# Causal decay matrix of the SSD chunk scan: order and fill value of the mask relative to the exponential

A Trainium2 kernel in Tile, reviewed for correctness before it was run.

## The reference

~~~python
import math
import jax, jax.numpy as jnp
from jax import lax
import numpy as np
D_MODEL = 1024
BATCH = 1
SEQ = 2048
DEPTH = 1
DEC_BATCH = 1
DEC_SEQ = 32
PAST_LEN = 2048
CHUNK = 64
Q_BLOCK = 128
SB_HEADS = 8
SB_HEAD_DIM = 64
SB_WIDTH = SB_HEADS * SB_HEAD_DIM
SSM_HEADS = 8
SSM_HEAD_DIM = 64
SSM_WIDTH = SSM_HEADS * SSM_HEAD_DIM
SSM_GROUPS = 2
SSM_HEADS_PER_GROUP = SSM_HEADS // SSM_GROUPS
D_STATE = 128
CONV_WIDTH = 4
CONV_DIM = SSM_WIDTH + 2 * SSM_GROUPS * D_STATE
MIX_WIDTH = SB_WIDTH + SSM_WIDTH
D_FF = -(-8 * D_MODEL // (3 * 256)) * 256
N_MOD = 6
SPLITS = [SB_WIDTH, 2 * SB_WIDTH, 3 * SB_WIDTH, 3 * SB_WIDTH + SSM_WIDTH,
          3 * SB_WIDTH + SSM_WIDTH + CONV_DIM]
IN_DIM = 3 * SB_WIDTH + SSM_WIDTH + CONV_DIM + SSM_HEADS
EPS = 1e-6
kernel_name = "hybrid_stickbreak_ssd_adaln_stream_step"
def rms_norm(x, g):
    xf = x.astype(jnp.float32)
    y = xf * lax.rsqrt(jnp.mean(xf * xf, axis=-1, keepdims=True) + EPS)
    return (y * g.astype(jnp.float32)).astype(x.dtype)
def stick_breaking(q, k, v, q_start):
    tq, tk = q.shape[1], k.shape[1]
    z = jnp.einsum("bqhd,bkhd->bhqk", q, k).astype(jnp.float32) * (SB_HEAD_DIM ** -0.5)
    q_pos = q_start + jnp.arange(tq)
    k_pos = jnp.arange(tk)
    mask = k_pos[None, :] < q_pos[:, None]
    log_beta = jax.nn.log_sigmoid(z)
    log_1mb = jnp.where(mask, log_beta - z, 0.0)
    after = lax.cumsum(log_1mb, axis=3, reverse=True) - log_1mb
    w = jnp.where(mask, jnp.exp(log_beta + after), 0.0)
    return jnp.einsum("bhqk,bkhd->bqhd", w.astype(v.dtype), v)
def ssd_scan(x, dt, a, b_in, c_in, init_state, chunk):
    bsz, l = x.shape[0], x.shape[1]
    nc = l // chunk
    xc = x.reshape(bsz, nc, chunk, SSM_GROUPS, SSM_HEADS_PER_GROUP, SSM_HEAD_DIM)
    dtc = dt.reshape(bsz, nc, chunk, SSM_GROUPS, SSM_HEADS_PER_GROUP)
    bc = b_in.reshape(bsz, nc, chunk, SSM_GROUPS, D_STATE)
    cc = c_in.reshape(bsz, nc, chunk, SSM_GROUPS, D_STATE)
    acum = jnp.cumsum(dtc * a, axis=2)
    causal = jnp.tril(jnp.ones((chunk, chunk), dtype=bool))[:, :, None, None]
    seg = acum[:, :, :, None] - acum[:, :, None, :]
    decay = jnp.exp(jnp.where(causal, seg, -jnp.inf))
    cb = jnp.einsum("bctgn,bcsgn->bctsg", cc, bc).astype(jnp.float32)
    mix = cb[..., None] * decay * dtc[:, :, None]
    y_diag = jnp.einsum("bctsgj,bcsgjp->bctgjp", mix, xc)
    xw = xc * (jnp.exp(acum[:, :, -1:] - acum) * dtc)[..., None]
    chunk_states = jnp.einsum("bctgn,bctgjp->bcgjpn", bc, xw)
    chunk_decay = jnp.exp(acum[:, :, -1])
    def step(state, inp):
        st, dec = inp
        return state * dec[..., None, None] + st, state
    final, prev = lax.scan(step, init_state,
                           (jnp.moveaxis(chunk_states, 1, 0), jnp.moveaxis(chunk_decay, 1, 0)))
    prev = jnp.moveaxis(prev, 0, 1)
    y_off = jnp.einsum("bctgn,bcgjpn->bctgjp", cc, prev) * jnp.exp(acum)[..., None]
    y = (y_diag + y_off).reshape(bsz, l, SSM_GROUPS, SSM_HEADS_PER_GROUP, SSM_HEAD_DIM)
    return y, final
def ssd_mixer(z, xbc_raw, dt_raw, conv_past, ssm_past, conv_w, conv_b, dt_bias, a_log, d_skip, g_ssm_out):
    bsz, l = xbc_raw.shape[0], xbc_raw.shape[1]
    full = jnp.concatenate([conv_past.astype(xbc_raw.dtype), xbc_raw], axis=1)
    conv = conv_b
    for i in range(CONV_WIDTH):
        conv = conv + full[:, i:i + l] * conv_w[i]
    new_conv = full[:, l:]
    xbc = jax.nn.silu(conv)
    xs, bs, cs = jnp.split(xbc, [SSM_WIDTH, SSM_WIDTH + SSM_GROUPS * D_STATE], axis=-1)
    x = xs.reshape(bsz, l, SSM_GROUPS, SSM_HEADS_PER_GROUP, SSM_HEAD_DIM)
    b_in = bs.reshape(bsz, l, SSM_GROUPS, D_STATE)
    c_in = cs.reshape(bsz, l, SSM_GROUPS, D_STATE)
    dt = jax.nn.softplus(dt_raw.astype(jnp.float32) + dt_bias.astype(jnp.float32))
    dt = dt.reshape(bsz, l, SSM_GROUPS, SSM_HEADS_PER_GROUP)
    a = -jnp.exp(a_log.astype(jnp.float32)).reshape(SSM_GROUPS, SSM_HEADS_PER_GROUP)
    init = ssm_past.astype(jnp.float32).reshape(bsz, SSM_GROUPS, SSM_HEADS_PER_GROUP, SSM_HEAD_DIM, D_STATE)
    chunk = CHUNK if l % CHUNK == 0 else l
    y, final = ssd_scan(x, dt, a, b_in, c_in, init, chunk)
    y = y + d_skip.reshape(SSM_GROUPS, SSM_HEADS_PER_GROUP)[..., None] * x
    y = rms_norm(y.reshape(bsz, l, SSM_WIDTH) * jax.nn.silu(z), g_ssm_out)
    return y, new_conv, final.reshape(bsz, SSM_HEADS, SSM_HEAD_DIM, D_STATE)
def trunk_layer(x, c, k_past, v_past, conv_past, ssm_past,
                w_ada, b_ada, g_norm1, w_in, g_q, g_k, g_attn_out, conv_w, conv_b,
                dt_bias, a_log, d_skip, g_ssm_out, w_out, g_norm2, w_gate, w_up, w_down):
    bsz, l, _ = x.shape
    mod = (jax.nn.silu(c) @ w_ada + b_ada)[:, None, :]
    shift1, scale1, gate1, shift2, scale2, gate2 = jnp.split(mod, N_MOD, axis=-1)
    h = rms_norm(x, g_norm1) * (1 + scale1) + shift1
    q, k, v, z, xbc_raw, dt_raw = jnp.split(h @ w_in, SPLITS, axis=-1)
    q = rms_norm(q.reshape(bsz, l, SB_HEADS, SB_HEAD_DIM), g_q)
    k = rms_norm(k.reshape(bsz, l, SB_HEADS, SB_HEAD_DIM), g_k)
    v = v.reshape(bsz, l, SB_HEADS, SB_HEAD_DIM)
    if k_past is None:
        attn = jnp.concatenate(
            [stick_breaking(q[:, s:s + Q_BLOCK], k[:, :s + Q_BLOCK], v[:, :s + Q_BLOCK], s)
             for s in range(0, l, Q_BLOCK)], axis=1)
        conv_past = jnp.zeros((bsz, CONV_WIDTH - 1, CONV_DIM), xbc_raw.dtype)
        ssm_past = jnp.zeros((bsz, SSM_HEADS, SSM_HEAD_DIM, D_STATE), jnp.float32)
    else:
        k_all = jnp.concatenate([k_past, k], axis=1)
        v_all = jnp.concatenate([v_past, v], axis=1)
        attn = stick_breaking(q, k_all, v_all, k_past.shape[1])
    attn = rms_norm(attn.reshape(bsz, l, SB_WIDTH), g_attn_out)
    ssm, new_conv, new_ssm = ssd_mixer(z, xbc_raw, dt_raw, conv_past, ssm_past, conv_w, conv_b,
                                       dt_bias, a_log, d_skip, g_ssm_out)
    mixed = jnp.concatenate([attn.astype(ssm.dtype), ssm], axis=-1) @ w_out
    x = x + gate1 * mixed
    h2 = rms_norm(x, g_norm2) * (1 + scale2) + shift2
    ff = (jax.nn.silu(h2 @ w_gate) * (h2 @ w_up)) @ w_down
    x = x + gate2 * ff
    return x, k, v, new_conv, new_ssm
def setup_inputs(seed: int = 0) -> dict:
    key = jax.random.key(seed)
    ks = jax.random.split(key, 32)
    f32 = jnp.float32
    def nrm(k, shape, scale):
        return jax.random.normal(k, shape, f32) * scale
    dt0 = jnp.exp(jax.random.uniform(ks[16], (DEPTH, SSM_HEADS), f32, math.log(1e-3), math.log(1e-1)))
    return {
        "x_prompt": nrm(ks[0], (BATCH, SEQ, D_MODEL), 1.0),
        "x_sample": nrm(ks[1], (DEC_BATCH, DEC_SEQ, D_MODEL), 1.0),
        "cache_k": nrm(ks[2], (DEPTH, DEC_BATCH, PAST_LEN, SB_HEADS, SB_HEAD_DIM), 1.0),
        "cache_v": nrm(ks[3], (DEPTH, DEC_BATCH, PAST_LEN, SB_HEADS, SB_HEAD_DIM), 1.0),
        "state_conv": nrm(ks[4], (DEPTH, DEC_BATCH, CONV_WIDTH - 1, CONV_DIM), 1.0),
        "state_ssm": nrm(ks[5], (DEPTH, DEC_BATCH, SSM_HEADS, SSM_HEAD_DIM, D_STATE), 0.5),
        "c_prompt": nrm(ks[6], (BATCH, D_MODEL), 1.0),
        "c_sample": nrm(ks[7], (DEC_BATCH, D_MODEL), 1.0),
        "w_ada": nrm(ks[8], (DEPTH, D_MODEL, N_MOD * D_MODEL), D_MODEL ** -0.5),
        "b_ada": nrm(ks[9], (DEPTH, N_MOD * D_MODEL), 0.01),
        "g_norm1": 1.0 + nrm(ks[10], (DEPTH, D_MODEL), 0.02),
        "w_in": nrm(ks[11], (DEPTH, D_MODEL, IN_DIM), D_MODEL ** -0.5),
        "g_q": 1.0 + nrm(ks[12], (DEPTH, SB_HEAD_DIM), 0.02),
        "g_k": 1.0 + nrm(ks[13], (DEPTH, SB_HEAD_DIM), 0.02),
        "g_attn_out": 1.0 + nrm(ks[14], (DEPTH, SB_WIDTH), 0.02),
        "conv_w": nrm(ks[15], (DEPTH, CONV_WIDTH, CONV_DIM), CONV_WIDTH ** -0.5),
        "conv_b": nrm(ks[17], (DEPTH, CONV_DIM), 0.01),
        "dt_bias": dt0 + jnp.log(-jnp.expm1(-dt0)),
        "a_log": jnp.log(jax.random.uniform(ks[18], (DEPTH, SSM_HEADS), f32, 1.0, 16.0)),
        "d_skip": 1.0 + nrm(ks[19], (DEPTH, SSM_HEADS), 0.02),
        "g_ssm_out": 1.0 + nrm(ks[20], (DEPTH, SSM_WIDTH), 0.02),
        "w_out": nrm(ks[21], (DEPTH, MIX_WIDTH, D_MODEL), MIX_WIDTH ** -0.5),
        "g_norm2": 1.0 + nrm(ks[22], (DEPTH, D_MODEL), 0.02),
        "w_gate": nrm(ks[23], (DEPTH, D_MODEL, D_FF), D_MODEL ** -0.5),
        "w_up": nrm(ks[24], (DEPTH, D_MODEL, D_FF), D_MODEL ** -0.5),
        "w_down": nrm(ks[25], (DEPTH, D_FF, D_MODEL), D_FF ** -0.5),
    }
def reference(x_prompt, x_sample, cache_k, cache_v, state_conv, state_ssm, c_prompt, c_sample,
              w_ada, b_ada, g_norm1, w_in, g_q, g_k, g_attn_out, conv_w, conv_b,
              dt_bias, a_log, d_skip, g_ssm_out, w_out, g_norm2, w_gate, w_up, w_down):
    xp, xs = x_prompt, x_sample
    kp_l, vp_l, cp_l, sp_l, ks_l, vs_l, cs_l, ss_l = [], [], [], [], [], [], [], []
    for i in range(DEPTH):
        lw = (w_ada[i], b_ada[i], g_norm1[i], w_in[i], g_q[i], g_k[i], g_attn_out[i], conv_w[i], conv_b[i],
              dt_bias[i], a_log[i], d_skip[i], g_ssm_out[i], w_out[i], g_norm2[i], w_gate[i], w_up[i], w_down[i])
        xp, kp, vp, cp, sp = trunk_layer(xp, c_prompt, None, None, None, None, *lw)
        xs, ks_, vs_, cs_, ss_ = trunk_layer(xs, c_sample, cache_k[i], cache_v[i], state_conv[i], state_ssm[i], *lw)
        kp_l.append(kp); vp_l.append(vp); cp_l.append(cp); sp_l.append(sp)
        ks_l.append(ks_); vs_l.append(vs_); cs_l.append(cs_); ss_l.append(ss_)
    y_prompt = xp.astype(x_prompt.dtype)
    y_sample = xs.astype(x_sample.dtype)
    return (y_prompt, y_sample,
            jnp.stack(kp_l), jnp.stack(vp_l), jnp.stack(cp_l), jnp.stack(sp_l),
            jnp.stack(ks_l), jnp.stack(vs_l), jnp.stack(cs_l), jnp.stack(ss_l))
_drawn_inputs = setup_inputs
def setup_inputs(seed=0):
    import zlib
    import numpy as np
    out = dict(_drawn_inputs(seed))
    spreads = {}
    factors = {'b_ada': 3.435,
     'g_q': 8.0,
     'g_k': 2.83,
     'g_attn_out': 7.938,
     'conv_b': 4.12,
     'd_skip': 8.0,
     'g_ssm_out': 7.603,
     'g_norm2': 4.841}
    for name, (base, spread) in spreads.items():
        noise = np.random.default_rng([zlib.crc32(name.encode()), seed]).standard_normal(out[name].shape)
        drawn = base * np.exp(spread * noise) if base else spread * noise
        out[name] = __import__('jax').numpy.asarray(drawn.astype(out[name].dtype))
    for name, factor in factors.items():
        out[name] = (out[name] * factor).astype(out[name].dtype)
    return out
~~~

## The kernel before

This version produced NaN or inf:

~~~text
NonfiniteError: dt.float32@E_2825_set+1024:[[2048, 128], [1, 128]]_acted has 1832 nonfinite elements, 11.181640625%
~~~

Parts that the change does not touch are left out, as marked.

~~~python
from contextlib import ExitStack
import concourse.bass as bass
import concourse.tile as tile
from concourse import mybir
from concourse.masks import make_identity
F32 = mybir.dt.float32
F32R = mybir.dt.float32r
AF = mybir.ActivationFunctionType
ALU = mybir.AluOpType
AX = mybir.AxisListType
PSUM = bass.MemoryType.PSUM
DRAM = bass.MemoryType.DRAM
P = 128
D = 1024
KB = 8
SEQ = 2048
DEC = 32
PAST = 2048
NT = SEQ + DEC
NH = 8
DFF = 2816
NQ = 4
SQ = 1
EPS = 1e-6
WP = 2112
def body(tc, nc, I, O):
    V, A, G, PE = nc.vector, nc.scalar, nc.gpsimd, nc.tensor
    ctx = ExitStack()
    with ctx:
        cp = ctx.enter_context(tc.tile_pool(name="cp", bufs=1))
        dr = ctx.enter_context(tc.tile_pool(name="dr", bufs=1, space=DRAM))
        wp = ctx.enter_context(tc.tile_pool(name="wp", bufs=2))
        sm = ctx.enter_context(tc.tile_pool(name="sm", bufs=4))
        dpool = [None]
        rpool = [wp, 2]
        def dense_ps(name="d"):
            return dpool[0].tile([P, 512], F32, tag="d", name=name)
        def load(dst, src):
            nc.sync.dma_start(dst, src)
        def store(dst, src):
            nc.sync.dma_start(dst, src)
        def split(h, l, src, eng=None):
            A.activation(h, src, AF.Copy)
            (eng or V).tensor_tensor(l, src, h.bitcast(F32), op=ALU.subtract)
        wcfg = [[G], 0]
        def wsplit(h, l, src, n, engs):
            c = 0
            while c < n:
                e = n if n - c < 640 else c + 512
                wcfg[1] += 1
                split(h[:, c:e], l[:, c:e], src[:, c:e], engs[wcfg[1] % len(engs)])
                c = e
        def wtiles():
            r = rpool[0].tile([P, WP], F32, tag="wr", name="wr", bufs=rpool[1])
            h = wp.tile([P, WP], F32R, tag="wh", name="wh", bufs=3)
            l = wp.tile([P, WP], F32R, tag="wl", name="wl", bufs=3)
            return r, h, l
        def piece(parts, n, engs=None):
            r, h, l = wtiles()
            for view, src in parts:
                load(view(r), src)
            wsplit(h, l, r, n, engs or wcfg[0])
            return h, l
        class Pieces:
            def __init__(self, thunks, look=1):
                self.t, self.q, self.look = list(thunks), [], look
            def fill(self, n):
                while self.t and len(self.q) < n:
                    self.q.append(self.t.pop(0)())
            def get(self):
                self.fill(1)
                r = self.q.pop(0)
                self.fill(self.look)
                return r
        def opiece(k0, hf, g, pool=None):
            if pool is None:
                r, h, l = wtiles()
            else:
                r = rpool[0].tile([P, WP], F32, tag="wr", name="wr", bufs=rpool[1])
                h, l = (pool.tile([P, 2048], F32R, tag=t, name=t, bufs=1) for t in ("oh", "ol"))
            v = lambda t: t[:, :2048].rearrange("p (k c) -> p k c", k=4)
            load(v(r), I["w_out"][0, k0 * P:(k0 + 4) * P, hf * 512:(hf + 1) * 512].rearrange("(k p) c -> p k c", p=P))
            r, h, l = v(r), v(h), v(l)
            for k in range(4):
                A.activation(h[:, k, :], r[:, k, :], AF.Copy, scale=g[:, k:k + 1])
                V.scalar_tensor_tensor(l[:, k, :], r[:, k, :], g[:, k:k + 1], h[:, k, :].bitcast(F32), op0=ALU.mult, op1=ALU.subtract)
            return h, l
        def kpiece(w, c0, n=256, extra=None, engs=None):
            tot = n + (extra[1] - extra[0] if extra else 0)
            kv = lambda t: t[:, : KB * tot].rearrange("p (k c) -> p k c", k=KB)
            parts = [(lambda t: kv(t)[:, :, 0:n], w[:, c0:c0 + n].rearrange("(k p) c -> p k c", p=P))]
            if extra:
                parts.append((lambda t: kv(t)[:, :, n:tot], w[:, extra[0]:extra[1]].rearrange("(k p) c -> p k c", p=P)))
            h, l = piece(parts, KB * tot, engs)
            return kv(h), kv(l)
        def mm3(out, pairs):
            n = len(pairs)
            for i, (sh, sl, mh, ml) in enumerate(pairs):
                PE.matmul(out, lhsT=sh, rhs=mh, start=(i == 0), stop=False)
                PE.matmul(out, lhsT=sh, rhs=ml, start=False, stop=False)
                PE.matmul(out, lhsT=sl, rhs=mh, start=False, stop=(i == n - 1))
        def rstd(dst, src, scale, eps):
            w = src.shape[-1]
            p = src.shape[0]
            t = sm.tile([P, 8], F32, tag="rs", name="rs")
            V.tensor_scalar(t[:p, :w], src, scale, eps, op0=ALU.mult, op1=ALU.add)
            G.tensor_tensor(dst, t[:p, :w], mhalf[:p, :w], op=ALU.pow)
        ident = cp.tile([P, P], F32, name="ident")
        make_identity(nc, ident)
        mhalf = cp.tile([P, 8], F32, name="mhalf")
        G.memset(mhalf, -0.5)
        one1 = cp.tile([P, 1], F32, name="one1")
        G.memset(one1, 1.0)
        KT = dr.tile([2, 4, P, SEQ], F32, name="KT")
        QT = dr.tile([2, 4, P, SEQ], F32, name="QT")
        VS = dr.tile([SEQ, NH, 2, 64], F32, name="VS")
        KTs = dr.tile([PAST // P + 1, 2, 64, 4, 2, P], F32, name="KTs")
        QTs = dr.tile([2, 4, P, DEC], F32, name="QTs")
        VSs = dr.tile([PAST + DEC, NH, 2, 64], F32, name="VSs")
        mixT = dr.tile([2, 4, P, NT], F32, name="mixT")
        h2D = dr.tile([2, KB, P, NT], F32, name="h2D")
        x1D = dr.tile([NT, D], F32, name="x1D")
        accD = dr.tile([NQ, 8, 512], F32, name="accD")
        accDs = dr.tile([8, DEC], F32, name="accDs")
        modD = dr.tile([48, 2, P], F32, name="modD")
        oD = dr.tile([DEC, 512], F32, name="oD")
        cols = cp.tile([P, P], F32, name="cols")
        mods = cp.tile([P, 48, 2], F32, name="mods")
        A1 = cp.tile([P, KB, 2], F32, name="A1")
        A2 = cp.tile([P, KB, 2], F32, name="A2")
        rsS = cp.tile([P, 20], F32, name="rsS")
        gac, gsc = cols[:, 104:108], cols[:, 108:112]
        def zps(name="z"):
            return pz.tile([P, 512], F32, tag="z", name=name)
        def tps(name="t"):
            return pT.tile([P, 512], F32, tag="t", name=name)
        NA = 3
# ... lines 138 to 140 left out
        def scan_tiles(at_, na=NA):
            aT = [at_.tile([P, 2, 257], F32, tag="aT", name=f"aT{i}", bufs=na) for i in range(na)]
            d1 = [at_.tile([P, 2, 257], F32, tag="d1", name=f"d1_{i}", bufs=2) for i in range(2)]
# ... lines 144 to 146 left out
        def scan(at_, aT, z, n, dd, first, end, mask, ns=2):
# ... lines 148 to 150 left out
            b = at_.tile([P, 2, 256], F32, tag="b", name="b", bufs=nb)
# ... lines 152 to 155 left out
            if mask is not None:
                pat, np_ = mask
                for p0 in range(0, P, np_):
                    for t, fill in ((av, 1.0), (bv, 0.0)):
                        t = t[p0:p0 + np_]
                        G.affine_select(out=t, in_=t, pattern=pat, compare_op=ALU.is_gt, fill=fill, base=0, channel_multiplier=1)
            if first:
                V.memset(dd[:, :, 256:257], 1.0)
            Pt = at_.tile([P, 2, 257], F32, tag="P", name="Pt", bufs=2)
# ... lines 165 to 182 left out
        def attn(g, at_, pre):
# ... lines 184 to 186 left out
            def front(hd, kc):
                hp, r0 = hd // 2, (hd % 2) * 64
                if kc == top:
                    Q = at_.tile([P, 512], F32R, tag="Q", name="Q", bufs=2)
                    for i in range(2):
                        load(Q[i * 64:(i + 1) * 64].bitcast(F32), QT[i, hp, r0:r0 + 64, g * 512:(g + 1) * 512])
                    heads[hd] = [Q, po.tile([P, 512], F32, tag="o", name="o")]
                Q = heads[hd][0]
                K = at_.tile([P, 2, 256], F32R, tag="K", name="K", bufs=3)
# ... lines 196 to 198 left out
                Vt = at_.tile([P, 2, P], F32R, tag="V", name="Vt", bufs=3)
# ... lines 200 to 215 left out
            def back(hd, kc, ws, Vt):
# ... lines 217 to 220 left out
                for kb in (1, 0):
# ... lines 222 to 225 left out
                    hh = at_.tile([P, 512], F32R, tag="hh", name="hh", bufs=2)
                    ll = at_.tile([P, 512], F32R, tag="ll", name="ll", bufs=2)
# ... lines 228 to 236 left out
                if kc == 0:
                    hp = hd // 2
                    if hd % 2 == 0:
                        heads["a"] = at_.tile([P, 512], F32, tag="ao", name="ao", bufs=1)
                    ao = heads["a"]
                    tmp = at_.tile([P, 512], F32, tag="P", name="otmp", bufs=2)[0:64]
                    A.activation(tmp, o[64:128, :], AF.Copy)
                    V.tensor_tensor(ao[r0:r0 + 64, :], o[0:64, :], tmp, op=ALU.add)
                    if hd % 2 == 1:
# ... lines 246 to 248 left out
                        sq = at_.tile([P, 512], F32, tag="P", name="sq", bufs=2)
# ... lines 250 to 262 left out
        def attn_s(at_):
            aT, d1 = scan_tiles(at_, 2)
            Qz = []
            for hs in range(2):
                qz = at_.tile([P, 4, P], F32R, tag="qz", name="qz", bufs=2)
# ... lines 268 to 274 left out
            os_ = [po.tile([P, 512], F32, tag="o", name="os0"), zps("os1")]
            chunks = [(PAST, DEC)] + [(c * 256, 256) for c in range(7, -1, -1)]
            for ci, (c0, n) in enumerate(chunks):
                z = zps()
                zv = z.rearrange("p (a b) -> p a b", a=2)[:, :, :n]
                for hs in range(2):
                    Ks = at_.tile([P, 2, 4, 2, P], F32R, tag="Ks", name="Ks", bufs=2)
# ... lines 282 to 295 left out
                for kb, kn in kbs:
# ... lines 297 to 299 left out
                    hh = at_.tile([P, 256], F32R, tag="hh", name="hh", bufs=2)
                    ll = at_.tile([P, 256], F32R, tag="ll", name="ll", bufs=2)
                    split(hh[:kn, :256], ll[:kn, :256], t[:kn, :256])
                    Vs = at_.tile([P, D], F32R, tag="Vs", name="Vs", bufs=2)
# ... lines 304 to 309 left out
            for hs in range(2):
                for h4 in range(4):
                    tmp = at_.tile([P, 64], F32, tag="ot2", name="ot2", bufs=2)
# ... lines 313 to 318 left out
            ot = at_.tile([DEC, 512], F32, tag="P", name="ot", bufs=2)
# ... lines 320 to 325 left out
            sq = at_.tile([P, 4, DEC], F32, tag="P", name="sq", bufs=2)
# ... lines 327 to 333 left out
        def gate_row(pool, m, hf, s, bufs):
            gr = pool.tile([P, 512], F32, tag="gr", name="gr", bufs=bufs)
            load(gr.rearrange("p (m c) -> p m c", m=4), modD[m + hf * 4:m + hf * 4 + 4, s].unsqueeze(0).to_broadcast([P, 4, P]))
            return gr
        def wssm(fs):
            W = [opiece(4, 0, gsc), opiece(4, 1, gsc, fs)]
            grs = [[gate_row(fs, 16, hf, s, 4) for s in range(2)] for hf in range(2)]
            for g in range(NQ + 1):
                t0, n, s = (g * 512, 512, 0) if g < NQ else (SEQ, DEC, 1)
                xsrc = I["x_prompt"][0, t0:t0 + n] if s == 0 else I["x_sample"][0]
                for b, c, m in blocks(n):
                    sH, sL = (fs.tile([P, 4, P], F32R, tag=x, name=x, bufs=3) for x in ("sH", "sL"))
                    for i, t in enumerate((sH, sL)):
                        load(t[:, :, :m].bitcast(F32), mixT[i, :, :, t0 + c:t0 + c + m].rearrange("k p t -> p k t"))
                    xt = fs.tile([P, D], F32, tag="xt", name="xt", bufs=3)
                    load(xt[:m], xsrc[c:c + m])
                    cc = g * 4 + b
                    for hf in range(2):
# ... lines 352 to 355 left out
                        x1 = fs.tile([P, 512], F32, tag="x1", name="x1", bufs=2)
# ... lines 357 to 360 left out
        class Wout:
# ... lines 362 to 365 left out
            def tile(self, tag, name, dt=F32):
                nb = {"K": 3, "b": 5, "Q": 2, "P": 2, "hh": 2, "ll": 2, "aT": NA}[tag] if self.g < NQ else 2
                w = 514 if tag == "aT" else 512
                return self.at.tile([P, w], dt, tag=tag, name=name, bufs=nb)[:, :512]
            def x1_load(self, i):
                b, c, m = self.tb[i % len(self.tb)]
                hf = i // len(self.tb)
                t = self.tile("K" if i < 3 and self.g < NQ else "b", "x1")
                load(t[:m], x1D[self.t0 + c:self.t0 + c + m, hf * 512:(hf + 1) * 512])
                self.x1[hf, b] = t
            def gate(self, hf):
                t = self.tile("Q", "gr")
                load(t.rearrange("p (m c) -> p m c", m=4), modD[16 + hf * 4:20 + hf * 4, self.s].unsqueeze(0).to_broadcast([P, 4, P]))
                self.gr.append(t)
            def pre(self):
                self.pf = Pieces([lambda hf=hf: opiece(0, hf, gac) for hf in range(2)])
                self.pf.fill(1)
                self.x1, self.gr = {}, []
                self.gate(0)
# ... lines 385 to 387 left out
            def norm2(self, b, c, m):
# ... lines 389 to 392 left out
                rs = sm.tile([P, 1], F32, tag="rsd", name="rsd")
                rstd(rs[:m], ss[:m, 0:1], 1.0 / D, EPS)
                xn = [self.tile("aT", "xn") for _ in range(2)]
# ... lines 396 to 399 left out
                for hf in range(2):
# ... lines 401 to 405 left out
                    hx = v4(self.tile("P", "hx"))
# ... lines 407 to 413 left out
                    hl = [v4(self.tile(x, "hl", F32R)) for x in ("hh", "ll")]
# ... lines 415 to 418 left out
            def run(self):
# ... lines 420 to 424 left out
                ra = sm.tile([P, 4], F32, tag="ra", name="ra", bufs=2)
                V.tensor_reduce(ra[:m0, :nb], stat[:m0, :, :nb].rearrange("p h b -> p b h"), axis=AX.X, op=ALU.add)
                rstd(ra[:m0, :nb], ra[:m0, :nb], 1.0 / 512, EPS)
                self.ss = {b: sm.tile([P, 2], F32, tag="s2", name="s2", bufs=8) for b, _, _ in tb}
                yield 3000
                lag = []
                for hf in range(2):
                    wh, wl = self.pf.get()
                    for b, c, m in tb:
                        ps = self.psum()
                        mm3(ps[:m], [(mH[:, k, c:c + m], mL[:, k, c:c + m], wh[:, k, :], wl[:, k, :]) for k in range(4)])
                        tm = self.tile("P", "tm")
# ... lines 437 to 448 left out
        NP_ = DFF // 256
# ... lines 450 to 453 left out
        PW = Pieces([t for g in range(NQ) for i in range(NP_)
                     for t in (lambda i=i: kpiece(I["w_gate"][0], i * 256), lambda i=i: kpiece(I["w_up"][0], i * 256),
                               lambda i=i: down(i))])
        def load_h(g, fp, ex):
            hp, hw = (ex, 544) if g == NQ - 1 else (fp, 512)
            hT = [[hp.tile([P, hw], F32R, tag=f"h{i}{k}", name=f"h{i}{k}", bufs=1) for k in range(KB)] for i in range(2)]
# ... lines 460 to 463 left out
        def ffn(g, fp, late, hT):
# ... lines 465 to 469 left out
            ya = fp.tile([P, 4, D], F32, tag="ya", name="ya", bufs=1)
            yas = ex.tile([DEC, D], F32, name="yas") if last else None
# ... lines 472 to 478 left out
            def residual():
# ... lines 480 to 482 left out
                def fetch():
# ... lines 484 to 487 left out
                    xt = (ex or fp).tile([P, 512], F32, tag="xf", name="xf", bufs=nx)
# ... lines 489 to 505 left out
            for pi in range(NP_):
# ... lines 507 to 511 left out
                for j in range(2):
                    cs_ = slice(j * P, (j + 1) * P)
                    aH = fp.tile([P, 512], F32R, tag="aH", name="aH", bufs=4)
                    aL = fp.tile([P, 512], F32R, tag="aL", name="aL", bufs=4)
                    sH, sL = (ex.tile([P, DEC], F32R, tag=x, name=x, bufs=4) for x in ("asH", "asL")) if last else (None, None)
                    for n0, n in halves:
                        pg = dense_ps("pg")
                        mm3(pg[:, :n], [(gh[:, k, cs_], gl[:, k, cs_], hT[0][k][:, n0:n0 + n], hT[1][k][:, n0:n0 + n]) for k in range(KB)])
                        sg = fp.tile([P, 512], F32, tag="sg", name="sg", bufs=2)
# ... lines 521 to 538 left out
                for b, c, m, tt in tbs:
                    for hf in range(2):
# ... lines 541 to 549 left out
                        else:
                            yt = fp.tile([P, 512], F32, tag="sg", name="yt", bufs=2)
# ... lines 552 to 561 left out
        def part_s():
            with tc.tile_pool(name="ats", bufs=1) as at_:
                abuf[0] = 2
                yield from attn_s(at_)
            with tc.tile_pool(name="wos", bufs=1) as wo:
# ... lines 567 to 569 left out
        with ExitStack() as pa:
            ap = pa.enter_context(tc.tile_pool(name="ap", bufs=2))
            pr_ = ExitStack()
            rp = pr_.enter_context(tc.tile_pool(name="rp", bufs=1, side="right"))
            pm = pr_.enter_context(tc.tile_pool(name="pm", bufs=5, space=PSUM, side="right"))
            dpool[0] = ctx.enter_context(tc.tile_pool(name="pdA", bufs=3, space=PSUM))
            def mps(name="m"):
                return pm.tile([P, 512], F32, tag="m", name=name)
            kp = pa.enter_context(tc.tile_pool(name="kp", bufs=1))
            def load_a(dst, src):
                nc.scalar.dma_start(dst, src)
            rows = ap.tile([P, P], F32, tag="rows", name="rows", bufs=1)
            rowc = kp.tile([16, P], F32, name="rowc")
# ... lines 583 to 586 left out
            colc = kp.tile([P, 16], F32, name="colc")
# ... lines 588 to 590 left out
            cs = sm.tile([P, 16], F32, tag="cs", name="cs", bufs=1)
# ... lines 592 to 594 left out
            cpk = ap.tile([P, KB, 4], F32R, name="cpk", bufs=1)
            A.activation(cpk[:, :, 0:2], csv, AF.Copy)
            V.tensor_tensor(cpk[:, :, 2:4], csv, cpk[:, :, 0:2].bitcast(F32), op=ALU.subtract)
            sel = ap.tile([4, 2], F32, name="sel", bufs=1)
# ... lines 599 to 611 left out
            def ada(m0, m1):
# ... lines 613 to 619 left out
                for b in range(m0, m1, 2):
# ... lines 621 to 629 left out
                    mr = ap.tile([4, 256], F32, tag="mr", name="mr", bufs=3)
# ... lines 631 to 638 left out
            S0 = rp.tile([P, 512], F32, name="S0", bufs=1)
            Ss = rp.tile([P, 512], F32, name="Ss", bufs=1)
            def setup_state():
                r3 = ap.tile([P, D], F32, tag="t4", name="r3", bufs=4)
# ... lines 643 to 647 left out
                st = ap.tile([P, 4, P], F32, tag="t4", name="st", bufs=4)
# ... lines 649 to 654 left out
            def cache_prep():
                def get(b):
                    ct = ap.tile([P, 512], F32, tag="t2", name="ck", bufs=5)
                    load(ct, I["cache_k"][0, 0, b * P:(b + 1) * P].rearrange("t h d -> t (h d)"))
                    vt = ap.tile([P, 512], F32, tag="t2", name="cv", bufs=5)
# ... lines 660 to 663 left out
                for b in range(16):
# ... lines 665 to 668 left out
                    hl = ap.tile([P, 4, 2, P], F32R, tag="t4", name="khl", bufs=4)
                    split(hl[:, :, 0, :], hl[:, :, 1, :], ps.rearrange("p (h t) -> p h t", h=4))
                    vhl = ap.tile([P, 8, 2, 64], F32R, tag="t4", name="vhl", bufs=4)
# ... lines 672 to 688 left out
            def load_x(q, i):
                src, m, s, c = xblocks(q)[i]
                xt = ap.tile([P, D], F32, tag="x", name="xt", bufs=3)
                load(xt[:m], src)
                xl[q, i] = xt
            def norm_x(q, i):
# ... lines 695 to 698 left out
                ss = sm.tile([P, 1], F32, tag="ss", name="ss")
                jk = ap.tile([P, D], mybir.dt.bfloat16, tag="t2", name="jk", bufs=5)
                A.activation(jk[:m], xt[:m], AF.Square, accum_out=ss[:m])
                rs = sm.tile([P, 1], F32, tag="rsd", name="rsd")
# ... lines 703 to 705 left out
            def make_h(q, hH, hL):
                bl = xblocks(q)
                for i, (src, m, s, c) in enumerate(bl):
# ... lines 709 to 713 left out
                    for hf in range(2):
# ... lines 715 to 719 left out
                        hx = ap.tile([P, 4, P], F32, tag="t2", name="hx", bufs=5)
# ... lines 721 to 736 left out
            def flip():
# ... lines 738 to 746 left out
                if b == 3:
                    for j in range(2):
                        hl = ap.tile([P, 2, 512], F32R, tag="t4", name="qhl", bufs=4)
                        split(hl[:, 0], hl[:, 1], st["p"][j])
                        store(TT[:, pi * 2 + j, :, t0:t0 + 512].rearrange("a p t -> p a t"), hl.bitcast(F32))
                if b == 4:
                    hs = ap.tile([P, 2, 2 * DEC], F32R, tag="qhs", name="qhs", bufs=2)
# ... lines 754 to 762 left out
            def proj(q, hH, hL, xc, zs, dtr, part):
# ... lines 764 to 767 left out
                for pi in range(4) if part == "x" else ():
# ... lines 769 to 771 left out
                    for j in range(2):
                        blk = pi * 2 + j
                        raw = ap.tile([P, 515], F32, tag="t2", name="raw", bufs=5)
                        rawS = ap.tile([P, 35], F32, tag="rawS", name="rawS", bufs=2) if last else None
# ... lines 776 to 792 left out
                        for rw, n, dst in todo:
                            acc = ap.tile([P, 512], F32, tag="t2", name="acc", bufs=5)
                            sg = ap.tile([P, 512], F32, tag="t2", name="sg", bufs=5)
# ... lines 796 to 801 left out
                for pi in range(2) if part == "z" else ():
                    wh, wl = PF.get()
                    n = 264 if pi == 0 else 256
                    for b, c, m in tbs:
                        ps = tok_mm(hH, hL, c, m, wh, wl, n)
                        sg = ap.tile([P, 512], F32, tag="t2", name="sg", bufs=5)
# ... lines 808 to 814 left out
                for c0, gr, TT, TTs, outs in {"k": ((512, gk, KT, KTs, (O["k_prompt"], O["k_sample"])),),
                                              "q": ((0, gq, QT, QTs, None),)}.get(part, ()):
                    for pi in range(2):
                        wh, wl = PF.get()
                        kst = {"out": (TT, TTs, pi, t0)}
                        for b, c, m in tbs:
                            ps = tok_mm(hH, hL, c, m, wh, wl, 256)
                            sq = ap.tile([P, 256], F32, tag="sq", name="sq", bufs=2)
                            kn = ap.tile([P, 256], F32, tag="kn", name="kn", bufs=4)
# ... lines 824 to 826 left out
                            A.activation(sq[:m], ps[:m, :256], AF.Square)
                            s4 = sm.tile([P, 4], F32, tag="s4", name="s4")
                            V.tensor_reduce(s4[:m], sq[:m].rearrange("p (h d) -> p h d", h=4), axis=AX.X, op=ALU.add)
                            r4 = sm.tile([P, 4], F32, tag="r4", name="r4")
                            rstd(r4[:m], s4[:m], 1.0, 64 * EPS)
                            V.tensor_tensor(k4, k4, r4[:m].unsqueeze(2).to_broadcast([m, 4, 64]), op=ALU.mult)
                            if outs is not None:
                                dst = outs[0][0, 0, t0 + c:t0 + c + m] if b < 4 else outs[1][0, 0]
                                store(dst[:, pi * 4:pi * 4 + 4, :], kn[:m].rearrange("p (h d) -> p h d", h=4))
                            klag.append((kst, b, c, m, kn))
                            if len(klag) > 2:
                                flip()
                            yield 24 * 256 / 2.4
                for pi in range(2) if part == "v" else ():
                    wh, wl = PF.get()
                    for b, c, m in tbs:
                        ps = tok_mm(hH, hL, c, m, wh, wl, 256)
                        if klag:
                            flip()
                        kn = ap.tile([P, 256], F32, tag="kn", name="vn", bufs=4)
                        A.activation(kn[:m], ps[:m, :256], AF.Copy)
                        vhl = ap.tile([P, 4, 2, 64], F32R, tag="t4", name="vhl", bufs=4)
                        pv = ps[:m, :256].rearrange("p (h d) -> p h d", h=4)
                        split(vhl[:m, :, 0, :], vhl[:m, :, 1, :], pv)
                        if b < 4:
                            dst, sc = O["v_prompt"][0, 0, t0 + c:t0 + c + m], VS[t0 + c:t0 + c + m]
                        else:
                            dst, sc = O["v_sample"][0, 0], VSs[PAST:PAST + DEC]
                        store(dst[:, pi * 4:pi * 4 + 4, :], kn[:m].rearrange("p (h d) -> p h d", h=4))
                        store(sc[:, pi * 4:pi * 4 + 4].rearrange("t h a d -> t (h a d)"),
                              vhl[:m].bitcast(F32).rearrange("p h a d -> p (h a d)"))
                        yield 24 * 256 / 2.4
            def ssd(q, xc, zs, dtr, S, Sx):
                last = q == SQ
                nb = 5 if last else 4
                n8 = nb * 8
                def tl(nm, w=40):
                    return rp.tile([P, w], F32, tag=nm, name=nm, bufs=1)
                v, s_, u, w_, p_, dt, dA = (tl(x) for x in ("sv", "s_", "su", "sw", "sp", "sdt", "sdA"))
                f = lambda t: t[:, :n8]
                b3 = lambda t: t[:, :n8].rearrange("p (c j) -> p c j", j=8)
                bc = lambda r: r.unsqueeze(1).to_broadcast([P, nb, 8])
                V.tensor_tensor(b3(v), dtr[:, :nb, :], bc(dtb), op=ALU.add)
                A.activation(f(s_), f(v), AF.Abs)
                A.activation(f(s_), f(s_), AF.Sigmoid, scale=-1.0)
                V.tensor_scalar(f(u), f(s_), -1.0, 2.0, op0=ALU.mult, op1=ALU.add)
                V.reciprocal(f(u), f(u))
                V.tensor_tensor(f(u), f(u), f(s_), op=ALU.mult)
                V.tensor_tensor(f(w_), f(u), f(u), op=ALU.mult)
                V.tensor_scalar(f(p_), f(w_), 2.0 / 17, None, op0=ALU.mult)
                for i in range(7, 0, -1):
                    V.scalar_tensor_tensor(f(p_), f(p_), 2.0 / (2 * i + 1), f(w_), op0=ALU.add, op1=ALU.mult)
                V.scalar_tensor_tensor(f(p_), f(p_), 2.0, f(u), op0=ALU.add, op1=ALU.mult)
                V.scalar_tensor_tensor(f(dt), f(v), 0.0, f(p_), op0=ALU.max, op1=ALU.add)
                V.tensor_tensor(b3(dA), b3(dt), bc(aneg), op=ALU.mult)
                if last:
                    G.memset(dA[32:64, 32:40], 0.0)
                    G.memset(dA[64:128, 32:40], 0.0)
                ps = mps()
                PE.matmul(ps[:, 0:n8], lhsT=tri, rhs=f(dA), start=True, stop=True)
                PE.matmul(ps[:, 64:64 + n8], lhsT=ones, rhs=f(dA), start=True, stop=True)
                ac = rp.tile([P, 3, 40], F32, tag="ac", name="ac", bufs=1)
                acm = rp.tile([P, 40], F32, tag="acm", name="acm", bufs=1)
                V.tensor_copy(acm[:, :n8], ps[:, 0:n8])
                V.tensor_copy(ac[:, 0, :n8], ps[:, 0:n8])
                V.tensor_tensor(ac[:, 1, :n8], ps[:, 64:64 + n8], acm[:, :n8], op=ALU.subtract)
                V.tensor_copy(ac[:, 2, :n8], ps[:, 64:64 + n8])
                psT = mps()
                for c in range(4):
                    PE.matmul(psT[0:8, c * P:(c + 1) * P], lhsT=dA[:, c * 8:c * 8 + 8], rhs=tri, start=True, stop=True)
                at = rp.tile([8, 512], F32, tag="at", name="at", bufs=1)
                V.tensor_copy(at, psT[0:8, :])
                store(accD[q], at)
                if last:
                    psS = mps()
                    PE.matmul(psS[0:8, 0:DEC], lhsT=dA[0:32, 32:40], rhs=tri[0:32, 0:32], start=True, stop=True)
                    ats = rp.tile([8, DEC], F32, tag="ats", name="ats", bufs=1)
                    V.tensor_copy(ats, psS[0:8, 0:DEC])
                    store(accDs, ats)
                    Es = rp.tile([DEC, 8, DEC], F32, tag="Es", name="Es", bufs=1)
                    load(Es.rearrange("p j t -> p (j t)"), accDs.rearrange("j t -> (j t)").unsqueeze(0).to_broadcast([DEC, 256]))
                yield 2000
                A.activation(ac[:, :, :n8], ac[:, :, :n8], AF.Exp)
                V.tensor_scalar(acm[:, :n8], acm[:, :n8], -1.0, None, op0=ALU.mult)
                def causal(e, k, m):
                    for j in range(8):
                        A.activation(e[:, j, :], e[:, j, :], AF.Exp, bias=acm[:m, k + j:k + j + 1])
                    G.affine_select(out=e, in_=e, pattern=[[0, 8], [1, m]], compare_op=ALU.is_ge, fill=0.0, base=0, channel_multiplier=-1)
                if last:
                    causal(Es, 32, DEC)
                def decay(c2):
                    E = rp.tile([P, 8, 256], F32, tag="E", name="E", bufs=1)
                    load(E, accD[q][:, c2 * 256:(c2 + 1) * 256].unsqueeze(0).to_broadcast([P, 8, 256]))
                    for c in range(2):
                        causal(E[:, :, c * P:(c + 1) * P], (c2 * 2 + c) * 8, P)
                    return E
                ch = [(c, c * P, P, "S", c) for c in range(4)]
                if last:
                    ch.append((4, 512, DEC, "Ss", 4))
                E = None
                for c, o, m, tg, ci in ch:
                    if c in (0, 2):
                        E = decay(c // 2)
                    Ec = Es if c == 4 else E[:, :, (c % 2) * P:(c % 2 + 1) * P]
                    St = S if tg == "S" else Sx
                    col = slice(ci * 8, ci * 8 + 8)
                    b64 = lambda a: a.unsqueeze(2).to_broadcast([m, 8, 64])
                    r8 = lambda t: t.rearrange("p (j d) -> p j d", j=8)
                    px = mps("px")
                    for j in range(4):
                        PE.transpose(px[:m, j * P:(j + 1) * P], xc[:, j, o:o + m], ident)
                    pb = mps("pb")
                    for j in range(2):
                        PE.transpose(pb[:m, j * P:(j + 1) * P], xc[:, 4 + j, o:o + m], ident)
                    for g in range(2):
                        PE.matmul(pb[:m, 256 + g * P:256 + g * P + m], lhsT=xc[:, 4 + g, o:o + m], rhs=xc[:, 6 + g, o:o + m],
                                  start=True, stop=True)
                    yield 1200
                    xdt = rp.tile([P, 512], F32, tag="ts", name="xdt", bufs=3)
                    V.tensor_tensor(r8(xdt[:m]), r8(px[:m]), b64(dt[:m, col]), op=ALU.mult)
                    xd = rp.tile([P, 512], F32, tag="ts", name="xd", bufs=3)
                    A.activation(xd[:m], px[:m], AF.Copy)
                    G.tensor_tensor(r8(xd[:m]), r8(xd[:m]), b64(dskip[:m]), op=ALU.mult)
                    xw = rp.tile([P, 512], F32, tag="ts", name="xw", bufs=3)
                    G.tensor_tensor(r8(xw[:m]), r8(xdt[:m]), b64(ac[:m, 1, col]), op=ALU.mult)
                    bt = rp.tile([P, 256], F32, tag="bt", name="bt", bufs=2)
                    A.activation(bt[:m], pb[:m, 0:256], AF.Copy)
                    M = ap.tile([P, 8, P], F32, tag="t4", name="M", bufs=4)
                    for g in range(2):
                        V.tensor_tensor(M[:m, g * 4:g * 4 + 4, :m], Ec[:m, g * 4:g * 4 + 4, :],
                                        pb[:m, 256 + g * P:256 + g * P + m].unsqueeze(1).to_broadcast([m, 4, m]), op=ALU.mult)
                    yield 1500
                    pyd = mps("pyd")
                    for j in range(8):
                        PE.matmul(pyd[:m, j * 64:(j + 1) * 64], lhsT=M[:m, j, :m], rhs=xdt[:m, j * 64:(j + 1) * 64], start=True, stop=True)
                    pyo = mps("pyo")
                    for g in range(2):
                        PE.matmul(pyo[:m, g * 256:(g + 1) * 256], lhsT=xc[:, 6 + g, o:o + m], rhs=St[:, g * 256:(g + 1) * 256], start=True, stop=True)
                    pst = mps("pst")
                    for g in range(2):
                        PE.matmul(pst[:, g * 256:(g + 1) * 256], lhsT=bt[:m, g * P:(g + 1) * P], rhs=xw[:m, g * 256:(g + 1) * 256], start=True, stop=True)
                    Sn = St
                    V.tensor_tensor(r8(Sn), r8(St), ac[:, 2, col].unsqueeze(2).to_broadcast([P, 8, 64]), op=ALU.mult)
                    V.tensor_tensor(Sn, pst, Sn, op=ALU.add)
                    y = rp.tile([P, 512], F32, tag="ts", name="y", bufs=3)
                    V.tensor_tensor(r8(y[:m]), r8(pyo[:m]), b64(ac[:m, 0, col]), op=ALU.mult)
                    V.tensor_tensor(y[:m], pyd[:m], y[:m], op=ALU.add)
                    G.tensor_tensor(y[:m], y[:m], xd[:m], op=ALU.add)
                    V.tensor_tensor(y[:m], y[:m], zs[:m, ci, :], op=ALU.mult)
                    ss = sm.tile([P, 1], F32, tag="ss", name="ss")
                    A.activation(xd[:m], y[:m], AF.Square, accum_out=ss[:m])
                    cc = 16 if c == 4 else q * 4 + c
                    rstd(rsS[:m, cc:cc + 1], ss[:m], 1.0 / 512, EPS)
                    yield 2500
                    pyT = mps("pyT")
                    pv = pyT[:, :4 * m].rearrange("p (k t) -> p k t", k=4)
                    for k in range(4):
                        PE.transpose(pv[:, k, :], y[:m, k * P:(k + 1) * P], ident[:m, :m])
                    hl = ap.tile([P, 2, 4, P], F32R, tag="t4", name="yhl", bufs=4)
                    split(hl[:, 0, :, :m], hl[:, 1, :, :m], pv)
                    for i in range(2):
                        tt = q * 512 + o if c < 4 else SEQ
                        store(mixT[i, :, :, tt:tt + m].rearrange("k p t -> p k t"), hl[:, i, :, :m].bitcast(F32))
                    yield 500
                return S, Sx
            def ssm_out(St, dst):
                ps = mps()
                for b in range(4):
                    PE.transpose(ps[:, b * P:(b + 1) * P], St[:, b * P:(b + 1) * P], ident)
                so = ap.tile([P, 512], F32, tag="t2", name="so", bufs=5)
                A.activation(so, ps, AF.Copy)
                store(dst[0, 0].rearrange("(b j) p n -> (j p) b n", j=2), so.rearrange("p (b n) -> p b n", b=4))
            def conv_out(ct, dst):
                for hf in range(2):
# ... lines 1001 to 1003 left out
                    so = ap.tile([P, 512], F32, tag="t2", name="co", bufs=5)
# ... lines 1005 to 1009 left out
            with tc.tile_pool(name="su", bufs=3) as su:
# ... lines 1011 to 1014 left out
            ones = kp.tile([P, P], F32, name="ones")
            G.memset(ones, 1.0)
            tri = kp.tile([P, P], F32, name="tri")
            G.memset(tri, 1.0)
            G.affine_select(out=tri, in_=tri, pattern=[[1, P]], compare_op=ALU.is_ge, fill=0.0, base=0, channel_multiplier=-1)
            gq = kp.tile([P, 64], F32, name="gq")
            gk = kp.tile([P, 64], F32, name="gk")
# ... lines 1022 to 1024 left out
            hrow = kp.tile([P, 3, 8], F32, name="hrow")
# ... lines 1026 to 1030 left out
            carry = kp.tile([P, KB, 3], F32, name="carry")
            G.memset(carry, 0.0)
            sconv = kp.tile([P, KB, 3], F32, name="sconv")
            hp_ = pa.enter_context(tc.tile_pool(name="hp", bufs=1))
            hH = hp_.tile([P, KB, 544], F32R, name="hH", bufs=1)
            hL = hp_.tile([P, KB, 544], F32R, name="hL", bufs=1)
            xc = rp.tile([P, KB, 544], F32, name="xc", bufs=1)
            zs = rp.tile([P, 5, 512], F32, name="zs", bufs=1)
            dtr = rp.tile([P, 5, 8], F32, name="dtr", bufs=1)
# ... lines 1040 to 1056 left out
            PF = Pieces([t for q in range(NQ) for p in "".join(seq[q]) for t in order[p]])
# ... lines 1058 to 1073 left out
            mrT = ap.tile([P, P], F32, tag="rows", name="mrT", bufs=1)
# ... lines 1075 to 1082 left out
            pz, pT, po = (px_.enter_context(tc.tile_pool(name=n, bufs=b_, space=PSUM, side="right")) for n, b_ in (("pz", 2), ("pT", 2), ("po", 1)))
            pa0 = ExitStack()
            at0 = pa0.enter_context(tc.tile_pool(name="at0", bufs=1, side="right"))
            a0 = attn(0, at0, lambda: None)
            merge2(pr(q, "v"), a0, 0.25, fin=False)
        with ExitStack() as pb_:
            mp = pb_.enter_context(tc.tile_pool(name="mp", bufs=1))
            mH = mp.tile([P, 4, 512], F32R, name="mH")
            mL = mp.tile([P, 4, 512], F32R, name="mL")
            stat = mp.tile([P, 4, 4], F32, name="stat")
            w0 = Wout(0, at0, dense_ps)
            with tc.tile_pool(name="fs", bufs=1) as fs:
                merge2(a0, wssm(fs), 1.6)
            px1 = ExitStack()
            at1 = px1.enter_context(tc.tile_pool(name="at1", bufs=1))
# ... lines 1098 to 1101 left out
            fp = pb_.enter_context(tc.tile_pool(name="fp", bufs=1, side="right"))
            late = {}
            def streamA():
# ... lines 1105 to 1108 left out
                for g in (2, 3):
                    with tc.tile_pool(name=f"at{g}", bufs=1) as at_:
# ... lines 1111 to 1114 left out
                late["ex"] = pb_.enter_context(tc.tile_pool(name="ex", bufs=1))
                dpool[0] = pb_.enter_context(tc.tile_pool(name="pdF", bufs=5, space=PSUM))
# ... lines 1117 to 1159 left out
_INS = ["x_prompt", "x_sample", "cache_k", "cache_v", "state_conv", "state_ssm", "c_prompt", "c_sample",
        "w_ada", "b_ada", "g_norm1", "w_in", "g_q", "g_k", "g_attn_out", "conv_w", "conv_b",
        "dt_bias", "a_log", "d_skip", "g_ssm_out", "w_out", "g_norm2", "w_gate", "w_up", "w_down"]
_OUTS = [("y_prompt", (1, SEQ, D)), ("y_sample", (1, DEC, D)),
# ... lines 1164 to 1167 left out
def kernel(**inputs):
# ... lines 1169 to 1173 left out
    for n in _INS:
        a = np.ascontiguousarray(inputs[n])
        arrays[f"in_{n}"] = a
        I[n] = nc.dram_tensor(f"in_{n}", a.shape, mybir.dt.from_np(a.dtype), kind="ExternalInput").ap()
    for n, shape in _OUTS:
        O[n] = nc.dram_tensor(f"out_{n}", shape, F32, kind="ExternalOutput").ap()
# ... lines 1180 to 1184 left out
~~~

## The change

Each SSD chunk needs the matrix exp(acum[t] − acum[s]) for t ≥ s and zero elsewhere. The change masks the broadcast `acum[t]` rows first, filling entries with t < s with `BIG = -1e30`, and only then applies `AF.Exp` with the per-partition bias −acum[s]. Masked entries underflow to exactly zero, so the exponential is never evaluated on the large positive differences above the diagonal. The prompt chunks (`E`) and the sample chunk (`Es`) share the same helper.

~~~diff
--- before.py
+++ after.py
@@ -21,8 +21,9 @@
 DFF = 2816
 NQ = 4
 SQ = 1
 EPS = 1e-6
+BIG = -1e30
 WP = 2112
 def body(tc, nc, I, O):
     V, A, G, PE = nc.vector, nc.scalar, nc.gpsimd, nc.tensor
     ctx = ExitStack()
@@ -908,11 +909,11 @@
                 yield 2000
                 A.activation(ac[:, :, :n8], ac[:, :, :n8], AF.Exp)
                 V.tensor_scalar(acm[:, :n8], acm[:, :n8], -1.0, None, op0=ALU.mult)
                 def causal(e, k, m):
+                    G.affine_select(out=e, in_=e, pattern=[[0, 8], [1, m]], compare_op=ALU.is_ge, fill=BIG, base=0, channel_multiplier=-1)
                     for j in range(8):
                         A.activation(e[:, j, :], e[:, j, :], AF.Exp, bias=acm[:m, k + j:k + j + 1])
-                    G.affine_select(out=e, in_=e, pattern=[[0, 8], [1, m]], compare_op=ALU.is_ge, fill=0.0, base=0, channel_multiplier=-1)
                 if last:
                     causal(Es, 32, DEC)
                 def decay(c2):
                     E = rp.tile([P, 8, 256], F32, tag="E", name="E", bufs=1)
~~~

## The check

The check is the build for the chip, then a run in the instruction-level simulator with its race detector on. The run must end, and the outputs must be finite and agree with the reference within bounds. The ways it can end:

A. it passes
B. a data race: two accesses to the same memory (SBUF, PSUM or DRAM) that nothing orders, a PSUM bank conflict among them
C. a semaphore race: a wait that different increments can meet, or an increment or clear that is not ordered with a wait and can change what the wait sees
D. deadlock or hang: instructions wait on each other for ever, whether the build finds the cycle, the simulator stops, or the run times out
E. NaN or inf turns up in an output or on the way
F. wrong values: finite, but they differ from the reference by more than the check allows
G. a read of memory that was never written or still holds another tile's data, or an access out of bounds
H. the build refuses the kernel: no space, an operand or instruction that the hardware rules do not allow, or a check of the builder such as low-precision accumulation
I. the chip stops the program with an error

## The review, before the run

**The reported failure.** The bad region is `E` at offset 1024 with rows of 128. In a `[P, 8, 256]` tile that is head j = 4 of an even chunk. Partition is s and the free index is t, and the old code computed exp(acum[t] − acum[s]) everywhere. `aneg` is negative, so acum falls with time and the difference is positive for t < s. With decay rates up to 16 over 128 steps it can pass fp32's exp limit of about 88.7. The count fits: 1832 of 16384 is 11.18 %, and the region t < s has 8128 entries. The old mask removed the infs only after they had been written.

**Mask polarity.** `pattern=[[0, 8], [1, m]]`, `channel_multiplier=-1` and `is_ge` keep t − s ≥ 0 and fill the rest. M is used as `lhsT=M[:m, j, :m]`, with s on partitions and t as the output row, so the kept half is the causal one. The diagonal stays. `tri` uses the same convention.

**Value after the mask.** The bias is `acm`, already negated by `V.tensor_scalar(..., -1.0, ...)`, so it is positive, at most some thousands. −1e30 plus that is still −1e30 in fp32, and its exp is 0. Then 0 times a finite `pb` value is 0. On the kept half the exponent is ≤ 0 up to rounding between the two matmul orders, so exp stays at about 1 or below. A fill of −inf is avoided, so the select's output is finite too.

**Other exponentials.** `ac` rows 0, 1 and 2 hold acum, total − acum and total, all non-positive up to rounding. The softplus uses `Sigmoid` of −|v| and a series with u ≤ 1/3, so it cannot overflow. Its coefficients 2/17 down to 2/3, then 2, match 2·atanh(u).

**Ordering.** The chain is now sync DMA load, GpSimd select, eight ScalarE exps, VectorE multiply into `M`. All work on one Tile-tracked tile, so each edge gets its wait. The select covers the full view `E[:, :, c*P:(c+1)*P]`; each exp covers `e[:, j, :]` inside it. The two chunk halves are disjoint. No explicit semaphore is touched.

**Slots.** `E` has `bufs=1`. The second `decay` is traced after chunk 1's `M` multiplies, the last readers of the first `E`. The moved select allocates nothing, so it adds no slot demand. The four uses of `ts` on three buffers are unchanged: `y` needs a slot only once `xdt`'s readers have been issued.

**Sample chunk.** `Es` is `[32, 8, 32]`, with m = 32, bias `acm[:32, 32+j]` and pattern counts 8 × 32. The shapes agree. `dA[32:128, 32:40]` is zeroed, so the column totals are right.

**Operand rules.** The in-place `affine_select` uses the same view, pattern and engine as before. Only the fill differs, a finite fp32 constant. It touches no PSUM, so the GpSimd restriction does not arise. `BIG` is defined at module level.

**Uninitialised reads.** Every byte of `E` and `Es` is loaded by DMA before the select. The doubtful input is `dtr[:, :nb, :]` for the last block, where rows 32–127 must have been initialised in code left out. The explicit zeroing of `dA` suggests the author handled those rows.

**Least trusted place.** This is not the edited helper but whatever runs after the point where the earlier run stopped: attention with `g_q` times 8 and `g_k` times 2.83, later SSD blocks, output projection and FFN. z has a spread of about 22, so the attention weights are sensitive to small errors in z. The hi/lo split in `mm3` and the product scan look built for that, but much of the code is not shown. No second fault is visible in the shown SSD path.

Chances: A 0.77, B 0.03, C 0.01, D 0.02, E 0.06, F 0.06, G 0.03, H 0.02, I 0.00.

Forecast: A

## The result

The version passed the check.

## Why

**What the earlier run decides.** The version before the change stopped with `E_2825_set+1024:[[2048, 128], [1, 128]]_acted has 1832 nonfinite elements`. A row of the `[P, 8, 256]` tile is 2048 elements, so offset 1024 is head j = 4 in the first half of a chunk pair. 1832 of 16384 is the printed 11.18 %, and fits inside the 8128 entries with t < s. There acum[t] − acum[s] is a positive sum of decay steps, and `AF.Exp` ran over it before the old mask. Only that order and the fill changed, and this version passed.

**Polarity.** With `base=0, channel_multiplier=-1, pattern=[[0, 8], [1, m]]` and `is_ge`, the kept entries have t − s ≥ 0. `lhsT=M[:m, j, :m]` contracts over s on partitions and produces row t, so this is the causal half. Swapped signs would keep the overflowing half and drop the wanted one.

**Fill value.** ScalarE adds the bias `acm[:m, k + j:k + j + 1]`, which is −acum[s] and positive. An inf in the old run means some difference above about 88.7, so some bias exceeded that too. −1e30 plus such a bias is still −1e30 in fp32, and exp gives 0. Keeping `fill=0.0` in the new position would give exp(−acum[s]) above the diagonal, up to inf. A fill of −100 would leave −100 + 89 = −11 where the bias is 89, and exp of that is about 1.7e-5 instead of 0; a larger bias would leave more. A fill of −inf would put a nonfinite value into `E`, which is what stopped the earlier run in a different guise. None of these three was run.

**Kept half.** acum falls along t, because `aneg` scales a positive dt, so the exponent is at most 0 up to rounding. `E` comes from the `psT` matmuls and `acm` from `ps`. On the diagonal the two agree up to rounding, so exp is near 1.

**Order of engines.** The DMA into `E`, the GpSimd select, eight ScalarE exps and the VectorE multiply into `M` all touch one tracked tile, and the tile framework derives the waits. The select covers all of the view `e`, and each exp covers `e[:, j, :]` inside it. In `decay` the two views `E[:, :, c * P:(c + 1) * P]` are disjoint. The race detector passed.

**Slot of `E`.** With `bufs=1`, the second `decay` of a block comes at c = 2. The readers of the first `E` are the `M` multiplies of c = 0 and c = 1, earlier in code order, so no wait cycle arises. The moved select allocates nothing.

**Sample chunk.** `causal(Es, 32, DEC)` uses m = 32 on a `[32, 8, 32]` tile with bias rows `acm[:32, 32+j]`, so the shapes agree.

**Not settled.** The failing report names `E`; it does not say whether `Es` would also have overflowed. The earlier run stopped there, so it shows nothing about the code after that point. The new pass does cover that code, but not which of its lines are close to a bound. No run separates the new order from the new fill.

## On a chip

The pass leaves open that the chip's `Exp` returns exactly 0 for an input near −1e30. The Trainium skill's page "ScalarE activation tables: per-element evaluation and per-set limits" says that values beyond a function's last binade go through a saturation cubic, but gives no value for exp at that size. Nothing shown is a chip run.

## The review in hindsight

The forecast of A was right. The deciding step was to place the overflow in the t < s region: the offset names a block of `E`, the sign of acum[t] − acum[s] picks the half of it, and the count fits inside that half. The review then followed the masked value through the bias: "−1e30 plus that is still −1e30 in fp32, and its exp is 0". Checking the polarity against `lhsT=M[:m, j, :m]` closed another way to get the mask wrong.

One statement had no number behind it: the bias was put at "at most some thousands" without a bound on dt. The conclusion does not depend on it, since fp32 steps near 1e30 are about 7.6e22, and a bias would have to come near 4e22 before it moved −1e30 by even one of them.

The place it trusted least, the code after the old stopping point, passed the check as well. The doubt about rows 32–127 of `dtr` rested on lines left out above, and the pass closes it for the simulator.

## What to carry to other kernels

When a mask removes values that a function may overflow on, apply the mask to the function's input: the earlier run here stopped on infs that the select after the exps would have overwritten. Choose a finite fill that swamps every bias applied later, check that any scale applied later neither flips its sign nor overflows it, work the result out in the dtype used, and check what the function returns at that input. When a mask moves across an exponential, its neutral fill changes too, from 0 after it to a large negative number before it.
